# A change to a kernel

A Trainium2 kernel in Tile. Each change is traced through the code before it is run; then its result is given, and at the end why.

## The inputs

From the reference program:

~~~python
D_MODEL = 1024
BATCH = 1
SEQ = 1024
DEPTH = 1
MEM_LEN = 256
SSM_WIDTH = D_MODEL // 2
SSM_GROUP = 16
SSM_GROUPS = SSM_WIDTH // SSM_GROUP
SSM_STATE = 64
SSM_LOG_STEP_MIN = math.log(1e-3)
SSM_LOG_STEP_MAX = math.log(1e-1)
GLA_WIDTH = D_MODEL - SSM_WIDTH
GLA_HEADS = 4
GLA_DV = GLA_WIDTH // GLA_HEADS
GLA_DK = GLA_DV // 2
GLA_KEY_WIDTH = GLA_HEADS * GLA_DK
GLA_GATE_RANK = 16
GLA_TAU = 16.0
GLA_CHUNK = 16
MIX_WIDTH = SSM_WIDTH + GLA_WIDTH
IN_COLS = SSM_WIDTH + 2 * GLA_KEY_WIDTH + 2 * GLA_WIDTH + GLA_GATE_RANK
MEM_HEADS = 4
MEM_HEAD_DIM = D_MODEL // MEM_HEADS
D_FF = 4 * D_MODEL
DN_ALPHA = (2.0 * DEPTH) ** 0.25
DN_BETA = (8.0 * DEPTH) ** -0.25
LN_EPS = 1e-5
kernel_name = "hybrid_s5_gla_memxattn_deepnorm"
~~~

The reference program's inputs, by name, type and shape:

~~~text
x: float32 [1, 1024, 1024]
mem: float32 [1, 256, 1024]
emb_ln_g: float32 [1024]
emb_ln_b: float32 [1024]
mem_ln_g: float32 [1024]
mem_ln_b: float32 [1024]
w_in: float32 [1, 1024, 2064]
ssm_lam_re: float32 [1, 32, 64]
ssm_lam_im: float32 [1, 32, 64]
ssm_log_step: float32 [1, 32]
ssm_b_re: float32 [1, 32, 64, 16]
ssm_b_im: float32 [1, 32, 64, 16]
ssm_c_re: float32 [1, 32, 16, 64]
ssm_c_im: float32 [1, 32, 16, 64]
ssm_d: float32 [1, 32, 16]
w_glu: float32 [1, 512, 512]
b_glu: float32 [1, 512]
w_gate_up: float32 [1, 16, 256]
b_gate: float32 [1, 256]
gla_norm_g: float32 [1, 512]
w_out: float32 [1, 1024, 1024]
ln1_g: float32 [1, 1024]
ln1_b: float32 [1, 1024]
w_mq: float32 [1, 1024, 1024]
w_mkv: float32 [1, 1024, 2048]
w_mo: float32 [1, 1024, 1024]
ln2_g: float32 [1, 1024]
ln2_b: float32 [1, 1024]
w_ff1: float32 [1, 1024, 4096]
w_ff2: float32 [1, 4096, 1024]
ln3_g: float32 [1, 1024]
ln3_b: float32 [1, 1024]
~~~

## The kernel

This version passes the check below. Parts that the changes do not touch are left out, as marked.

~~~python
from contextlib import ExitStack, contextmanager
import concourse.bass as bass
import concourse.tile as tile
from concourse import mybir
from concourse._compat import with_exitstack
F32 = mybir.dt.float32
F32R = mybir.dt.float32r
I32 = mybir.dt.int32
U8 = mybir.dt.uint8
AF = mybir.ActivationFunctionType
ALU = mybir.AluOpType
AX = mybir.AxisListType
PSUM = bass.MemoryType.PSUM
DRAM = bass.MemoryType.DRAM
P = 128
D = 1024
SEQ = 1024
NT = SEQ // P
MEM = 256
NG = 32
NJ = NG // 2
SH = 16
T = 8
EPS = 1e-5
ALPHA = 2.0 ** 0.25
TAU = 16.0
LEVELS = (1, 2, 4, 8, 16, 32, 64)
MAGIC = 12582912.0
FP = 30
FA = 2.6
FB = 4
FT = 4
LIGHT = 191
MT = 64
ML = 15
GE = 2.6
GA = 8.0
MW = 3
MV0 = 3
MO0 = 2
MWR = 4
MWU = 7
MQK = 3
MVV = 11
MW1 = 3
MV1 = 3
MO1 = 3
MQ0 = 255
ON = 206
MWA = 15
LAGO = 3
MWS = 11
MW0 = 13
MD = 255
MU1 = 89
LEADU = 4
EDGE = 8
RE = 160
OE = 16
PP = 0
# ... lines 61 to 68 left out
TE = 1
CM = 255
GLN = 53
KE = 32
GD = (0,)
GB = 5.0
GC = 15
# ... lines 76 to 84 left out
):
    nc = tc.nc
    V = nc.vector
    A = nc.scalar
    G = nc.gpsimd
    PE = nc.tensor
# ... lines 91 to 93 left out
    NGRP = 16
    dram = ctx.enter_context(tc.tile_pool(name="dram", bufs=1, space=DRAM))
    h0_d = dram.tile([SEQ, D], F32, name="h0_d")
    u_d = dram.tile([512, T, P], F32, name="u_d")
    y_d = dram.tile([512, T, P], F32, name="y_d")
    gk_d = dram.tile([P, 2, SEQ], F32, name="gk_d")
    v_d = dram.tile([SEQ, 512], F32, name="v_d")
    sr_d = dram.tile([SEQ, 512], F32, name="sr_d")
    a_d = dram.tile([D, D], F32, name="a_d")
    vw_d = dram.tile([D, D], F32, name="vw_d")
    g_d = dram.tile([7, NGRP, P, 512], F32, name="g_d")
    p1_d = dram.tile([EDGE, P, 512], F32, name="p1_d")
    taps_d = dram.tile([NJ // 2, SH, 2, 2, 2 * P], F32, name="taps_d")
    const = ctx.enter_context(tc.tile_pool(name="const", bufs=1))
    small = ctx.enter_context(tc.tile_pool(name="small", bufs=4))
    rowp = ctx.enter_context(tc.tile_pool(name="rowp", bufs=1))
    rawp = ctx.enter_context(tc.tile_pool(name="rawp", bufs=4))
    wp = ctx.enter_context(tc.tile_pool(name="wp", bufs=5))
    arena = ctx.enter_context(tc.tile_pool(name="arena", bufs=9))
    stage = ctx.enter_context(tc.tile_pool(name="stage", bufs=2))
    psp = ctx.enter_context(tc.tile_pool(name="psp", bufs=2, space=PSUM))
    def slot(name, shape, dtype=F32):
        return arena.tile(shape, dtype, tag="s", name=name)
    def bank(tag="d", shape=(P, 512)):
        return psp.tile(list(shape), F32, tag=tag, bufs={"d": 3, "s": 3, "g": 2}[tag], name="ps_" + tag)
    def traced(e):
        return next(i for i in reversed(nc.cur_bb.bb.instructions) if i.engine == e.engine)
    @contextmanager
    def behind(*ins):
        with ExitStack() as z:
            for i in ins or (traced(V),):
                z.enter_context(tc.issue_after(i))
            yield
    def ts(e, o, i, s1, s2=None, op0=ALU.mult, op1=None):
        if s2 is None:
            e.tensor_scalar(out=o, in0=i, scalar1=s1, scalar2=None, op0=op0)
        else:
            e.tensor_scalar(out=o, in0=i, scalar1=s1, scalar2=s2, op0=op0, op1=op1)
    def tt(e, o, a, b, op):
        e.tensor_tensor(out=o, in0=a, in1=b, op=op)
    def stt(e, o, a, s, b, op0, op1):
        e.scalar_tensor_tensor(out=o, in0=a, scalar=s, in1=b, op0=op0, op1=op1)
    def act(o, i, f=AF.Copy, **kw):
        A.activation(out=o, in_=i, func=f, **kw)
    def split(hi, lo, src, scale=None, e=nc.vector):
        if scale is None:
            act(hi, src)
            tt(e, lo, src, hi.bitcast(F32), ALU.subtract)
        else:
            act(hi, src, scale=scale)
            stt(V, lo, src, scale, hi.bitcast(F32), ALU.mult, ALU.subtract)
    P3 = ((0, 0), (0, 1), (1, 0))
    def mm3(o, lhs, rhs, first, last, more=False):
        for n, (i, j) in enumerate(P3):
            PE.matmul(o, lhs(i), rhs(j), start=first and n == 0, stop=last and n == 2, skip_group_check=more)
    def rsqrt1(y, v, eps, t):
        vh, w = t[:, 0:1], t[:, 1:2]
        ts(V, vh, v, eps, -0.5, ALU.add, ALU.mult)
        ts(V, y.bitcast(I32), vh.bitcast(I32), -0.5, 1597463007.0 - 2.0 ** 30 - 2.0 ** 22, ALU.mult, ALU.add)
        for _ in range(3):
            stt(V, w, y, vh, y, ALU.mult, ALU.mult)
            stt(V, y, w, 1.5, y, ALU.add, ALU.mult)
    def rsqrt_n(y, v, eps, t):
        n = y.shape[1]
        vh, w = t[:, 0:n], t[:, n:2 * n]
        ts(V, vh, v, eps, -0.5, ALU.add, ALU.mult)
        ts(V, y.bitcast(I32), vh.bitcast(I32), -0.5, 1597463007.0 - 2.0 ** 30 - 2.0 ** 22, ALU.mult, ALU.add)
        for _ in range(3):
            tt(V, w, y, y, ALU.mult)
            tt(V, w, w, vh, ALU.mult)
            stt(V, y, w, 1.5, y, ALU.add, ALU.mult)
    ident = const.tile([P, P], F32, name="ident")
    G.memset(ident, 0.0)
    G.affine_select(out=ident, in_=ident, compare_op=ALU.not_equal, fill=1.0, base=0,
                    pattern=[[-1, P]], channel_multiplier=1)
    def eng(bits, i):
        return V if bits >> i & 1 else G
    def weight(src, shape, e=nc.vector, hl=None):
        raw = rawp.tile(shape, F32, tag="raw", name="raw")
        nc.sync.dma_start(out=raw, in_=src)
        if hl is None:
            hl = wp.tile([P, 2] + list(shape[1:]), F32R, tag="w", name="hl")
        split(hl[:, 0], hl[:, 1], raw, e=e)
        return hl
    def wcols(src, k0, c0, e=nc.vector, hl=None):
        return weight(src[k0 * P:(k0 + 2) * P, c0:c0 + 512].rearrange("(k p) n -> p k n", p=P), [P, 2, 512], e, hl)
    def ln_rows(g, b):
        r = rowp.tile([P, 2, D], F32, tag="row", name="row")
        for i, v in enumerate((g, b)):
            if len(v.shape) == 1:
                v = v.rearrange("(o n) -> o n", o=1)
            nc.sync.dma_start(out=r[:, i, :], in_=v.to_broadcast([P, D]))
        return r
    def norm_stats(xt, st=None):
        mv = small.tile([P, 2], F32, tag="mv", name="mv")
        tq = small.tile([P, 4], F32, tag="tq", name="tq")
        half_done = st is not None
        if not half_done:
            st = small.tile([P, 2, 6], F32, tag="st", name="st")
        for i in range(1 if half_done else 0, 2):
            V.bn_stats(out=st[:, i, :], in_=xt[:, i * 512:(i + 1) * 512])
        V.bn_aggr(out=mv, in_=st)
        rsqrt1(tq[:, 0:1], mv[:, 1:2], EPS, tq[:, 1:3])
        return mv, tq
# ... lines 198 to 214 left out
    def transposes(src_ap, dst):
        for b in range(2):
            pt = bank("s", (P, 4, P))
            for j in range(4):
                PE.transpose(pt[:, j, :], src_ap(4 * b + j), ident)
            hi, lo = dst(b)
            split(hi, lo, pt)
    act(small.tile([P, 1], F32, tag="sm2", name="a0"), ident[:, 0:1], AF.Tanh)
    mrow = slot("mrow", [P, 4, D])
    mnT = slot("mnT", [P, 2, 8, MEM], F32R)
    prm_s = slot("prm", [P, 4096])
# ... lines 226 to 254 left out
    lst = const.tile([P, 2], F32, name="lst")
# ... lines 256 to 259 left out
    G.tensor_copy(out=pm[64:80, :].rearrange("j (g p) -> j g p", g=2),
                  in_=lst[64:80, :].unsqueeze(2).to_broadcast([16, 2, 64]))
# ... lines 262 to 266 left out
    def h0(k, hl):
        return h0T[k // 4][hl][:, k % 4, :]
    class Filler:
        def __init__(self, *streams):
            self.streams = list(streams)
        def __iter__(self):
            for z in self.streams:
                yield from z
        def run(self, us=1e9):
            while us > 0 and self.streams:
                c = next(self.streams[0], None)
                if c is None:
                    self.streams.pop(0)
                else:
                    us -= c
    def alternate(*streams):
        streams = [(iter(z), n) for z, n in streams]
        while streams:
            for z in list(streams):
                for _ in range(z[1]):
                    c = next(z[0], None)
                    if c is None:
                        streams.remove(z)
                        break
                    yield c
    def mem_w(c0):
        bits = {0: MW, D: MV0}.get(c0, MV1 if c0 >= D else MW1)
        return [weight(w_mkv[kk * 512:(kk + 1) * 512, c0:c0 + 256].rearrange("(k p) n -> p k n", p=P), [P, 4, 256],
                       eng(bits, kk))
                for kk in range(2)]
    def mem_proj(ws):
        ps = bank("d", (P, 2, MEM))
        for dk in range(2):
            for k in range(8):
                mm3(ps[:, dk, :], lambda i: ws[k // 4][:, i, k % 4, dk * P:(dk + 1) * P],
                    lambda j: mnT[:, j, k, :], k == 0, k == 7)
            yield 2.6
        o = stage.tile([P, 2, 2, MEM], F32R, tag="kv", bufs=1, name="kvT")
        split(o[:, 0], o[:, 1], ps)
        return o
    def mem_load(h):
        ws = mem_w(h * 256)
        raws = []
        for ch in range(2):
            raw = rawp.tile([P, 4, 256], F32, tag="raw", name="wq")
            nc.sync.dma_start(out=raw, in_=w_mq[ch * 512:(ch + 1) * 512, h * 256:(h + 1) * 256]
                              .rearrange("(k p) n -> p k n", p=P))
            raws.append(raw)
        return ws, raws
    def mem_wqT(raw, tag):
        wq = wp.tile([P, 2, 2, 512], F32R, tag="w", name="wqT")
        for dk in range(2):
            ps = bank(tag, (P, 4, P))
            for ck in range(4):
                PE.transpose(ps[:, ck, :], raw[:, ck, dk * P:(dk + 1) * P], ident)
            split(wq[:, 0, dk, :], wq[:, 1, dk, :], ps.rearrange("p a c -> p (a c)"))
        return wq
    def mem_stream(heads, tag, room=None):
        nxt = mem_load(heads[0])
        yield 0
        for h in heads:
# ... lines 328 to 334 left out
            for r0 in range(0, D, 256):
# ... lines 336 to 341 left out
                st = stage.tile([P, 2, MEM], F32, tag="rt", bufs=3, name="ast")
# ... lines 343 to 352 left out
            for n in range(2):
                for mt in range(2):
# ... lines 355 to 359 left out
                    st = (prm_s[:, z:z + 512] if room is not None and z
                          else stage.tile([P, 512], F32, tag="rt", bufs=3, name="vst"))
# ... lines 362 to 365 left out
    def z_block(w, tok, t, epi):
        po = bank()
        for k in range(8):
            mm3(po, lambda i: tok(h0(k, i), t), lambda j: w[k // 2][:, j, k % 2, :], k == 0, k == 7)
        epi(t, po)
    def z_tm(w, tok, epi):
        for t in range(NT):
            z_block(w, tok, t, epi)
    def tok_block(ap, t):
        return ap[:, t * P:(t + 1) * P]
    def tok_stride(ap, t):
        return ap.rearrange("p (c t) -> p t c", t=T)[:, t, :]
    def load_x(tk):
        nc.sync.dma_start(out=xs[tk // 4][:, tk % 4, :], in_=x[tk * P:(tk + 1) * P, :])
# ... lines 380 to 395 left out
    def r_epi(t, po):
        th_ = stage.tile([P, 512], F32, tag="rt", bufs=3, name="rt")
        act(th_, po, AF.Tanh, scale=0.5)
        if srs:
            srs.pop()()
        stt(V, th_, th_, 1.0, po, ALU.add, ALU.mult)
        tt(eng(RE, t), th_, th_, ng, ALU.mult)
        srs.append(lambda: nc.scalar.dma_start(out=sr_d[t * P:(t + 1) * P, :], in_=th_))
    def embed(tk):
        xt = xs[tk // 4][:, tk % 4, :]
        layer_norm(xt, rows, LIGHT >> tk & 1)
        transposes(lambda k: xt[:, k * P:(k + 1) * P],
                   lambda b: tuple(h0T[b][hl][:, :, tk * P:(tk + 1) * P] for hl in range(2)))
        nc.scalar.dma_start(out=h0_d[tk * P:(tk + 1) * P, :], in_=xt)
    bglu = const.tile([P, 4], F32, name="bglu")
    bgate = const.tile([P, 2], F32, name="bgate")
    for tk in range(3):
        embed(tk)
        load_x(tk + 4)
        if tk == PP:
            pps = bank("g")
            PE.transpose(pps[:, 0:P], pm, ident)
            act(prm_s[:, 0:96], pps[:, 0:96])
            act(bglu, pps[:, 96:100], scale=0.5)
            act(bgate, pps[:, 100:102])
            cps = bank("g", (P, 2, 4, 64))
            for ri in range(2):
                for i in range(4):
                    for g in range(2):
                        PE.matmul(cps[64 * g:64 * g + 64, ri, i, :], cn[:, ri, i, :],
                                  ident.rearrange("p (j g h) -> p g j h", g=2, h=SH)[:, g], start=True, stop=True)
            act(prm_s[:, 2432:2944], cps.rearrange("p r i n -> p (r i n)"))
        if tk:
            z_block(wr, tok_block, tk - 1, r_epi)
    scr = prm_s[:, 0:1024].rearrange("p (a j) -> p a j", j=NJ)
    scr_n = [0]
    def pt(n=1):
        i = scr_n[0]
        scr_n[0] += n
        return scr[:, i, :] if n == 1 else scr[:, i:i + n, :]
    e = V
    prm = pt(6)
    lr, li, ls = prm[:, 0, :], prm[:, 2, :], prm[:, 4, :]
    cst = prm_s[:, 2432:2944]
    for tk in range(3, NT):
        embed(tk)
        if tk == 3:
            load_x(7)
        z_block(wr, tok_block, tk - 1, r_epi)
    wup = [prm_s[0:32, z:z + P] for z in (2304, 3968)]
    for a in range(2):
        for r in range(2):
            nc.sync.dma_start(out=wup[a][16 * r:16 * r + 16, :], in_=w_gate_up[:, a * P:(a + 1) * P])
    wg_raw = prm_s[:, 1664:1792].rearrange("p (k n) -> p k n", n=16)
    nc.sync.dma_start(out=wg_raw, in_=w_in[:, 2048:2064].rearrange("(k p) n -> p k n", p=P))
    wg = stage.tile([P, 8, 32], F32R, tag="cn", bufs=1, name="wg")
    split(wg[:, :, 0:16], wg[:, :, 16:32], wg_raw)
    glr = [prm_s[0:32, z:z + 512] for z in (1792, 3456)]
    for th in range(2):
        po = bank()
# ... lines 456 to 460 left out
    z_block(wr, tok_block, NT - 1, r_epi)
    wu = [wcols(w_in, 2 * kp, 0, eng(MWU, kp)) for kp in range(4)]
    split_u = traced(V)
    srs.pop()()
    def gate(th, a):
        po = bank("s")
        PE.matmul(po, wup[a], glr[th], start=True, stop=True)
        t1, t2 = (stage.tile([P, 512], F32, tag="rt", bufs=3, name="gst") for _ in range(2))
        act(t1, po, AF.Abs, bias=bgate[:, a:a + 1])
        act(t1, t1, AF.Exp, scale=-1.0)
        act(t1, t1, AF.Ln, bias=1.0)
        ts(V, t2, po, bgate[:, a:a + 1], 0.0, ALU.add, ALU.min)
        tt(V, t2, t2, t1, ALU.subtract)
        nc.sync.dma_start(out=gk_d[:, a, th * 512:(th + 1) * 512], in_=t2)
    gates = [(th, a) for th in range(2) for a in range(2)]
    par = rowp.tile([P, 2352], F32, tag="row", name="par")
    par_n = [0]
    def keep(*dims):
        n = 1
        for d in dims:
            n *= d
        o = par_n[0]
        par_n[0] += n
        names = "abcd"[:len(dims)]
        return par[:, o:o + n].rearrange("p (" + " ".join(names) + ") -> p " + " ".join(names),
                                         **dict(zip(names, dims)))
    C2 = keep(2, NJ, SH)
    V.tensor_copy(C2.rearrange("p r j h -> p (r j h)"), cst)
    Dt, ED = pt(), keep(NJ, SH)
    for gl in range(2):
        pr_ = slice(64 * gl, 64 * gl + SH)
        nc.sync.dma_start(out=Dt[pr_], in_=ssm_d[0].rearrange("(j g) h -> g h j", g=2)[gl])
        tt(G, ED[pr_], ident[pr_, pr_].unsqueeze(1).to_broadcast([SH, NJ, SH]),
           Dt[pr_].unsqueeze(2).to_broadcast([SH, NJ, SH]), ALU.mult)
    LOG2E, LN2H, LN2L = 1.4426950408889634, 0.693359375, -2.12194440e-4
    etmp = [pt() for _ in range(6)]
    def exp_parts(z):
        zc, n, r, em, sc, kk = etmp
        ex, ex1 = pt(), pt()
        ts(e, zc, z, 88.0, -90.0, ALU.min, ALU.max)
        ts(e, n, zc, LOG2E, MAGIC, ALU.mult, ALU.add)
        ts(e, n, n, MAGIC, op0=ALU.subtract)
        stt(e, r, n, -LN2H, zc, ALU.mult, ALU.add)
        stt(e, r, n, -LN2L, r, ALU.mult, ALU.add)
        ts(e, em, r, 1.0 / 5040)
        for c in (1.0 / 720, 1.0 / 120, 1.0 / 24, 1.0 / 6, 0.5, 1.0):
            stt(e, em, em, c, r, ALU.add, ALU.mult)
        ts(e, kk, n, 127.0, 0.0, ALU.add, ALU.max)
        ts(e, sc.bitcast(I32), kk, 8388608.0)
        stt(e, ex, em, 1.0, sc, ALU.add, ALU.mult)
        tt(e, em, em, sc, ALU.mult)
        stt(e, ex1, sc, -1.0, em, ALU.add, ALU.add)
        return ex, ex1
    def cmul(e, o_re, o_im, a_re, a_im, b_re, b_im, t):
        tt(e, o_re, a_re, b_re, ALU.mult)
        tt(e, t, a_im, b_im, ALU.mult)
        tt(e, o_re, o_re, t, ALU.subtract)
        tt(e, o_im, a_re, b_im, ALU.mult)
        tt(e, t, a_im, b_re, ALU.mult)
        tt(e, o_im, o_im, t, ALU.add)
    step, _ = exp_parts(ls)
    zre, zim = pt(), pt()
    tt(e, zre, lr, step, ALU.mult)
    tt(e, zim, li, step, ALU.mult)
    mag, mag1 = exp_parts(zre)
    kk, hh, x2, sn, cm1, cs = (pt() for _ in range(6))
    ts(e, kk, zim, 0.15915494309189535, MAGIC, ALU.mult, ALU.add)
    ts(e, kk, kk, MAGIC, op0=ALU.subtract)
    src = zim
    for c in (6.28125, 0.0019350051879882812, 3.0199159819e-07):
        stt(e, hh, kk, -c, src, ALU.mult, ALU.add)
        src = hh
    ts(e, hh, hh, 0.5)
    tt(e, x2, hh, hh, ALU.mult)
    f = [1.0]
    for i in range(1, 18):
        f.append(f[-1] * i)
    ts(e, sn, x2, -1.0 / f[15])
    for i, sg in ((13, 1), (11, -1), (9, 1), (7, -1), (5, 1), (3, -1)):
        stt(e, sn, sn, sg / f[i], x2, ALU.add, ALU.mult)
    stt(e, sn, sn, 1.0, hh, ALU.add, ALU.mult)
    ts(e, cs, x2, 1.0 / f[16])
    for i, sg in ((14, -1), (12, 1), (10, -1), (8, 1), (6, -1), (4, 1), (2, -1)):
        stt(e, cs, cs, sg / f[i], x2, ALU.add, ALU.mult)
    ts(e, cs, cs, 1.0, op0=ALU.add)
    stt(e, cm1, sn, -2.0, sn, ALU.mult, ALU.mult)
    stt(e, sn, sn, 2.0, cs, ALU.mult, ALU.mult)
    ts(e, cs, cm1, 1.0, op0=ALU.add)
    pw = keep(2, 9, NJ)
    tw = pt(4)
    G.memset(pw[:, 0, 0, :], 1.0)
    G.memset(pw[:, 1, 0, :], 0.0)
    tt(e, pw[:, 0, 1, :], mag, cs, ALU.mult)
    tt(e, pw[:, 1, 1, :], mag, sn, ALU.mult)
    n = 1
    while n < 8:
        bc = [pw[:, r, n, :].unsqueeze(1).to_broadcast([P, n, NJ]) for r in range(2)]
        cmul(e, pw[:, 0, n + 1:2 * n + 1, :], pw[:, 1, n + 1:2 * n + 1, :],
             pw[:, 0, 1:n + 1, :], pw[:, 1, 1:n + 1, :], bc[0], bc[1], tw[:, 0:n, :])
        n *= 2
    m8 = keep(NJ)
    tt(e, m8, mag, mag, ALU.mult)
    tt(e, m8, m8, m8, ALU.mult)
    tt(e, m8, m8, m8, ALU.mult)
    pr, pi_ = cs, sn
    for i in range(3):
        o = (pt(), pt())
        cmul(e, o[0], o[1], pr, pi_, pr, pi_, tw[:, 0, :])
        pr, pi_ = o
    E0 = keep(2, 16, NJ)
    E1 = keep(2, 8, NJ)
    te = pt(8)
    for Et, cnt in ((E0, 16), (E1, 8)):
        G.memset(Et[:, 0, 0, :], 1.0)
        G.memset(Et[:, 1, 0, :], 0.0)
        n = 1
        while n < cnt:
            bc = [z.unsqueeze(1).to_broadcast([P, n, NJ]) for z in (pr, pi_)]
            cmul(e, Et[:, 0, n:2 * n, :], Et[:, 1, n:2 * n, :], Et[:, 0, 0:n, :], Et[:, 1, 0:n, :],
                 bc[0], bc[1], te[:, 0:n, :])
            o = (pt(), pt())
            cmul(e, o[0], o[1], pr, pi_, pr, pi_, tw[:, 0, :])
            pr, pi_ = o
            n *= 2
    order = ExitStack()
    order.enter_context(behind(split_u))
    nre, den, fre, fim = (pt() for _ in range(4))
    tt(e, nre, mag1, cs, ALU.mult)
    tt(e, nre, nre, cm1, ALU.add)
    tt(e, den, lr, lr, ALU.mult)
    tt(e, fre, li, li, ALU.mult)
    tt(e, den, den, fre, ALU.add)
    V.reciprocal(den, den)
    aim = pw[:, 1, 1, :]
    tt(e, fre, nre, lr, ALU.mult)
    tt(e, hh, aim, li, ALU.mult)
    tt(e, fre, fre, hh, ALU.add)
    tt(e, fre, fre, den, ALU.mult)
    tt(e, fim, aim, lr, ALU.mult)
    tt(e, hh, nre, li, ALU.mult)
    tt(e, fim, fim, hh, ALU.subtract)
    tt(e, fim, fim, den, ALU.mult)
    Bb = keep(2, NJ, SH)
    b2 = prm_s[:, 1024:1792].rearrange("p (r j h) -> p r j h", r=3, j=NJ)
    for ri, b in enumerate((ssm_b_re, ssm_b_im)):
        nc.sync.dma_start(out=b2[:, ri], in_=b[0].rearrange("(j g) p h -> (g p) j h", g=2))
    cmul(G, Bb[:, 0], Bb[:, 1], b2[:, 0], b2[:, 1], fre.unsqueeze(2).to_broadcast([P, NJ, SH]),
         fim.unsqueeze(2).to_broadcast([P, NJ, SH]), b2[:, 2])
    mask = const.tile([P, 5, 64], U8, name="mask")
    mk = prm_s[:, 0:5 * P].rearrange("p (a t) -> p a t", a=5)
    ii, jj, xf, gt, ge = (mk[:, i, :] for i in range(5))
    ii, jj = ii.bitcast(I32), jj.bitcast(I32)
    G.iota(ii, pattern=[[1, P]], base=0, channel_multiplier=0)
    G.iota(jj, pattern=[[0, P]], base=0, channel_multiplier=1)
    tt(V, gt, ii, jj, ALU.is_gt)
    tt(V, ii, ii, jj, ALU.bitwise_xor)
    tt(V, xf, ii, gt, ALU.mult)
    def right(ap, s, two):
        return ap.rearrange("p (n w s) -> p n w s", w=2, s=s)[:, :, two, :]
    for li, s in enumerate(LEVELS[:5]):
        ts(V, ge, xf, float(s), op0=ALU.is_ge)
        stt(V, mask[:, li, :].rearrange("p (n s) -> p n s", s=s), right(xf, s, 1), float(2 * s),
            right(ge, s, 1), ALU.is_lt, ALU.mult)
    NB = 2
    class Batch:
        def __init__(self, bt):
            self.bt = bt
            sa = slot("s5", [P, 4096])
            def region(o, pat, **kw):
                n = 1
                for v in kw.values():
                    n *= v
                return sa[:, o:o + n].rearrange(pat, **kw)
            self.uT = region(0, "p (g c) -> p g c", g=2 * NB, c=P)
            self.Mt = region(512, "p (g j n) -> p g j n", j=NB, g=2, n=P)
            self.Wt = region(1024, "p (r j n) -> p r j n", r=2, j=NB, n=P)
            self.wtmp = region(1536, "p (r j n) -> p r j n", r=2, j=NB, n=P)
            self.S = region(1024, "p (r j c) -> p r j c", r=2, j=NB, c=P)
            self.rot = region(2048, "p (r j c) -> p r j c", r=2, j=NB, c=P)
            self.rs = region(2560, "p (r j c) -> p r j c", r=2, j=NB, c=P)
            self.Vt = region(3072, "p (r j t h) -> p r j t h", r=2, j=NB, t=9, h=SH)
            self.tmp = region(3648, "p (j c) -> p j c", j=NB, c=P)
            self.tmp9 = region(0, "p (r j t h) -> p r j t h", r=2, j=NB, t=9, h=SH)
    rows2 = [slice(0, 64), slice(64, 128)]
    def s5_t0(b):
        j0 = b.bt * NB
        js = slice(j0, j0 + NB)
        def outer(e, o, w, a, m, shape, signs):
            shape = [P] + shape
            for r in range(2):
                for q in range(2):
                    tt(e, (o, w)[r][:, q], a(q ^ r).to_broadcast(shape), m(r).to_broadcast(shape), ALU.mult)
            for q in range(2):
                if signs[q]:
                    tt(e, o[:, q], o[:, q], w[:, q], signs[q])
                else:
                    stt(e, o[:, q], o[:, q], -1.0, w[:, q], ALU.mult, ALU.subtract)
        outer(V, b.Vt, b.tmp9, lambda q: C2[:, q, js, :].unsqueeze(2),
              lambda r: pw[:, r, :, js].rearrange("p t j -> p j t").unsqueeze(3), [NB, 9, SH], (ALU.subtract, None))
        w_, t_ = (z.rearrange("p r j (t h) -> p r j t h", t=T) for z in (b.wtmp, b.rs))
        outer(V, w_, t_, lambda q: Bb[:, q, js, :].unsqueeze(2),
              lambda r: pw[:, r, 0:8, js].rearrange("p t j -> p j t")[:, :, ::-1].unsqueeze(3), [NB, T, SH],
              (ALU.subtract, ALU.add))
        w_, t_ = (z.rearrange("p r j (a b) -> p r j a b", a=8) for z in (b.rot, b.S))
        outer(eng(CM, b.bt), w_, t_, lambda q: E0[:, q, :, js].rearrange("p a j -> p j a").unsqueeze(2),
              lambda r: E1[:, r, :, js].rearrange("p a j -> p j a").unsqueeze(3), [NB, 8, 16], (ALU.subtract, ALU.add))
    def s5_t1(b):
        wps = bank("g", (P, 2 * NB, P))
        for r in range(2):
            for j in range(NB):
                PE.transpose(wps[:, r * NB + j, :], b.wtmp[:, r, j, :], ident)
        act(b.Wt.rearrange("p r j n -> p (r j n)"), wps.rearrange("p a n -> p (a n)"))
    def s5_t2(b):
        j0 = b.bt * NB
        taps = b.rs.rearrange("p r j c -> p (r j c)").rearrange("p (j n) -> p j n", j=NB)
        G.memset(taps[0:80, :, 0:P], 0.0)
        tps = [bank("g", (P, NB, P)) for _ in range(2)]
        prs = [slice(64 * gl, 64 * gl + SH) for gl in range(2)]
        for j in range(NB):
            for r in range(2):
# ... lines 681 to 683 left out
        for pr_, z in zip(prs, tps):
            act(taps[pr_, :, P + SH:2 * P], z[pr_, :, SH:P])
            tt(V, taps[pr_, :, P:P + SH], z[pr_, :, 0:SH], ED[pr_, j0:j0 + NB], ALU.add)
        td = taps_d[b.bt]
        for gl in range(2):
            nc.sync.dma_start(out=td[:, gl], in_=taps[64 * gl:64 * gl + SH])
# ... lines 690 to 692 left out
    def s5_m1(b):
        for g in range(2 * NB):
            r0 = (2 * b.bt * NB + g) * SH
            nc.sync.dma_start(out=b.uT[:, g, :], in_=u_d[r0:r0 + SH].rearrange("h t c -> t h c"))
    def s5_m2(b):
        js = slice(b.bt * NB, b.bt * NB + NB)
        rs, rot, tmp, S_, w_ = b.rs, b.rot, b.tmp, b.S, b.wtmp
        bps = bank("s", (P, 2, NB, P))
        for j in range(NB):
            for gl in range(2):
                for r in range(2):
                    PE.matmul(bps[gl * 64:gl * 64 + 64, r, j, :], b.Wt[:, r, j, gl * 64:gl * 64 + 64],
                              b.uT[:, 2 * j + gl, :], start=True, stop=True)
        ro = [rot[:, r].unsqueeze(1).to_broadcast([P, 2, NB, P]) for r in range(2)]
        tt(V, rs, bps, ro[0], ALU.mult)
        tt(V, w_, bps[:, ::-1], ro[1], ALU.mult)
        tt(V, rs[:, 0], rs[:, 0], w_[:, 0], ALU.add)
        tt(V, rs[:, 1], rs[:, 1], w_[:, 1], ALU.subtract)
        act(tmp, m8[:, js].unsqueeze(2).to_broadcast([P, NB, P]))
        G.memset(tmp[:, :, 0:1], 0.0)
        for r in range(2):
# ... lines 714 to 718 left out
        tt(V, S_[:, :, :, 1:P], rs[:, :, :, 0:P - 1], ro[0], ALU.mult)
        tt(V, w_[:, :, :, 1:P], rs[:, ::-1, :, 0:P - 1], ro[1], ALU.mult)
        for r in range(2):
            tt(V, S_[:, r, :, 1:P], S_[:, r, :, 1:P], w_[:, r, :, 1:P], (ALU.subtract, ALU.add)[r])
    def s5_m3(b):
        gl1 = b.rs.rearrange("p r j c -> p (r j) c").rearrange("p (j g) c -> p j g c", g=2)
        ys = [bank("s", (P, NB, P)) for _ in range(2)]
        for j in range(NB):
            for gl in range(2):
                PE.matmul(ys[gl][:, j, :], b.Mt[:, gl, j, :], b.uT[:, 2 * j + gl, :], start=True, stop=False)
            for r in range(2):
                for gl in range(2):
                    PE.matmul(ys[gl][:, j, :], b.Vt[rows2[gl], r, j, 1:9, :].rearrange("p t h -> p (t h)"),
                              b.S[rows2[gl], r, j, :], start=False, stop=r == 1)
        for gl, yps in enumerate(ys):
            y_ = gl1[:, :, gl, :]
            act(y_, yps, AF.Square, scale=0.21145921592587034)
# ... lines 736 to 739 left out
        for g in range(2 * NB):
            r0 = (2 * b.bt * NB + g) * SH
            nc.sync.dma_start(out=y_d[r0:r0 + SH].rearrange("h t c -> t h c"), in_=gl1[:, g, :])
    NBT = NJ // NB
    bat = {}
    def s5(stage_, i):
        if i < NBT:
            if stage_ is s5_t0:
                bat[i] = Batch(i)
            stage_(bat[i])
    s5(s5_t0, 0)
    order.close()
    qk = slot("qk", [P, 4, SEQ])
    G.memset(qk[:, 0, 0:1], 0.0)
    def z_fm(w, fo, th):
        po = bank()
        for k in range(8):
            mm3(po, lambda i: w[k // 2][:, i, k % 2, fo * P:(fo + 1) * P],
                lambda j: h0(k, j)[:, th * 512:(th + 1) * 512], k == 0, k == 7)
        return po
    wgl = []
    def z_stream():
        wqk = []
        for fo in range(4):
            us = stage.tile([P, T, P], F32, tag="kv", bufs=1, name="us")
# ... lines 765 to 782 left out
        for t in range(NT):
# ... lines 784 to 788 left out
            vs = stage.tile([P, 512], F32, tag="rt", bufs=3, name="vs")
# ... lines 790 to 820 left out
    dc, o = {}, 0
    for s in LEVELS + (P,):
        w = 2 * SEQ // s
        dc[s] = g1[:, o:o + w].rearrange("p (a t) -> p a t", a=2)
        o += w
    dc_all = g1[:, 0:o]
    nc.sync.dma_start(out=dc[1], in_=gk_d)
    for s in LEVELS:
        pair = dc[s].rearrange("p a (n w) -> p a n w", w=2)
        tt(V, dc[2 * s], pair[:, :, :, 0], pair[:, :, :, 1], ALU.add)
    act(dc_all, dc_all, AF.Exp, scale=1.0 / TAU)
    dcl = const.tile([P, 2, NT], F32, name="dcl")
    G.tensor_copy(out=dcl, in_=dc[P])
# ... lines 834 to 838 left out
        def __init__(self, name):
            self.t, self.name = {}, name
        def __call__(self, kh, th):
            if (kh, th) not in self.t:
                self.t[kh, th] = slot(f"{self.name}{kh}{th}", [P, 2, 4, 512], F32R)
            return self.t[kh, th]
        def lhs(self, k, i, t):
            return self(k // 4, t // 4)[:, i, k % 4, (t % 4) * P:(t % 4 + 1) * P]
        def rhs(self, k, j, th):
            return self(k // 4, th)[:, j, k % 4, :]
        def dst(self, t):
            return lambda b: tuple(self(b, t // 4)[:, hl, :, (t % 4) * P:(t % 4 + 1) * P] for hl in range(2))
    ya = Act("y")
    def y_split(th, k):
        hi, lo = (ya(0, th)[:, i, k, :].rearrange("p (c t) -> p c t", t=T) for i in range(2))
        with behind(traced(V), traced(A)):
            split(hi, lo, Y0[:, k, :].rearrange("p (t c) -> p c t", t=T)[:, th * 64:(th + 1) * 64, :], scale=0.25)
    R = []
    def res(t):
        return R[t // 4][:, t % 4, :]
    def load_res(th):
        R.append(slot(f"R{th}", [P, 4, D]))
        for t in range(4 * th, 4 * th + 4):
            nc.sync.dma_start(out=res(t), in_=h0_d[t * P:(t + 1) * P, :])
    ys = []
    def next_y():
        if ys:
            y_split(*ys.pop(0))
    def glu_stream():
# ... lines 868 to 874 left out
        for fo in range(4):
            for th in range(2):
                cs_ = slice(th * 512, (th + 1) * 512)
                po = bank()
                for k in range(4):
# ... lines 880 to 887 left out
    def out_stream():
        while ys:
            next_y()
        load_res(1)
# ... lines 892 to 905 left out
    Q = g2.rearrange("p (a h t) -> p a h t", a=2, h=2)
    K = qk[:, 2:4, :]
    Am = g3.rearrange("p (c h t) -> p c h t", c=8, h=4)
    S = stage.tile([P, 2, P], F32, tag="cn", bufs=1, name="S")
# ... lines 910 to 912 left out
    hrow = [slice(0, 64), slice(64, 128)]
    def pick(ap, s, two):
        return ap.rearrange("p a (n w s) -> p a n w s", w=2, s=s)[:, :, :, two, :]
    def scores(c, s, po):
        for a in range(2):
            xr = Q[:, a, :, c * P:(c + 1) * P].rearrange("p h (n w s) -> p h n w s", w=2, s=s)[:, :, :, 1, :]
            PE.matmul(po[:, 2 * a:2 * a + 2], K[:, a, c * P:(c + 1) * P], xr, start=True, stop=True)
    prod = y1f[:, 0:2048].rearrange("p (a t) -> p a t", a=2)
    ones2 = const.tile([P, 4], F32, name="ones2")
# ... lines 922 to 926 left out
    def diagonal(hb):
# ... lines 928 to 937 left out
        dg = small.tile([P, 16], F32, tag="dg", bufs=2, name="dg")
        V.tensor_copy(dg, po.rearrange("p c a h -> p (c a h)"))
        tt((G, V)[hb], Am[:, 4 * hb:4 * hb + 4].rearrange("p c h t -> p (c h) t"),
           ident.unsqueeze(1).to_broadcast([P, 16, P]), dg.unsqueeze(2).to_broadcast([P, 16, P]), ALU.mult)
    def level(hb, li, s):
        if s == 64:
            ps = bank("g", (P, 2, 4, 64))
# ... lines 945 to 976 left out
    for li, s in enumerate(LEVELS):
# ... lines 978 to 983 left out
    def gla_load(tk):
        nc.sync.dma_start(out=v_[tk % 2], in_=v_d[tk * P:(tk + 1) * P, :])
        nc.sync.dma_start(out=sr_[tk % 2], in_=sr_d[tk * P:(tk + 1) * P, :])
    def gla_keys(tk):
        kp_ = bank("s", (P, 2, P))
        for a in range(2):
            PE.transpose(kp_[:, a, :], K[:, a, tk * P:(tk + 1) * P], ident)
        act(K[:, :, tk * P:(tk + 1) * P], kp_)
    def gla_chunk(tk):
# ... lines 993 to 1009 left out
        sq = small.tile([P, 12], F32, tag="sq", name="sq")
# ... lines 1011 to 1026 left out
    def gla_out(tk):
        yp = bank("s", (P, 4, P))
        for h in range(4):
            PE.transpose(yp[:, h, :], Am[:, tk, h, :], ident)
        split(*ya.dst(tk)(1), yp)
    late = []
    def flush(keep=0):
        while len(late) > keep:
            late.pop(0)()
    def block(a, w, ks, n, t, epi, lag):
        po = bank()
        for k in ks:
            mm3(po, lambda i: a.lhs(k, i, t), lambda j: w[(k - ks[0]) // 2][:, j, k % 2, :], k == ks[0], k == ks[-1])
        flush(lag - 1)
        epi(n, t, po)
    def dense(a, wsrc, epi, lag, room=(), ahead=None):
        for n in range(2):
            w = [wcols(wsrc, 2 * kp, n * 512, eng(MD, 4 * n + kp), room[kp] if n == 0 and kp < len(room) else None)
                 for kp in range(4)]
            if n and ahead:
                ahead()
            for t in range(NT):
                block(a, w, range(8), n, t, epi, lag)
    def post_norm(put, rows, scale=ALPHA, ahead=False):
        half = stage.tile([P, NT, 2, 6], F32, tag="cn", bufs=1, name="half") if ahead else None
# ... lines 1052 to 1088 left out
    def softmax_epi(n, t, po):
        sm = small.tile([P, 3, 2], F32, tag="sm", name="sm")
        V.reduce_max(out=sm[:, 0, :], in_=po.rearrange("p (h m) -> p h m", h=2), axis=AX.X)
        ts(V, sm[:, 0, :], sm[:, 0, :], -1.0 / 16.0)
        pr_ = stage.tile([P, 2, MEM], F32, tag="rt", bufs=3, name="prob")
# ... lines 1094 to 1098 left out
        def tail():
            pt_ = bank("s", (P, 4, P))
            for b in range(4):
                PE.transpose(pt_[:, b, :], pr_[:, b // 2, (b % 2) * P:(b % 2 + 1) * P], ident)
            hi, lo = pa.dst(t)(n)
            split(hi, lo, pt_)
# ... lines 1105 to 1108 left out
    def xpart(n):
        if n not in xp:
            xp[n] = slot("x" + n, [P, 2, 4, 512], F32R)
        return xp[n]
    def x_cut(n, m, src, e=nc.vector):
        split(xpart(n)[:, 0, :, m * P:(m + 1) * P], xpart(n)[:, 1, :, m * P:(m + 1) * P], src, e=e)
    def x_tile(t):
# ... lines 1116 to 1118 left out
        def turn(src):
            pt = bank("s", (P, 4, P))
            for j in range(4):
                PE.transpose(pt[:, j, :], src[:, j * P:(j + 1) * P], ident)
            return pt
# ... lines 1124 to 1127 left out
        d1, d3, d2 = (stage.tile([P, 512], F32, tag="rt", bufs=3, name="xd") for _ in range(3))
# ... lines 1129 to 1141 left out
    UP = (("a11", "b11", "g", True), ("a12", "b21", "g", False), ("s1", "t1", "s", True), ("s3", "t3", "d", False),
# ... lines 1143 to 1149 left out
    def w1_load(j):
        if j in w1r or j >= len(segs):
            return
        (g, ks), w1r[j] = segs[j], {}
        if len(ks) == 5:
            nc.sync.dma_start(out=pr1[:, g % 4], in_=p1_d[g])
        for f_ in range(1 if len(ks) == 2 else 2):
            raw = rawp.tile([P, 8, P], F32, tag="raw", name="raw")
            nc.sync.dma_start(out=raw, in_=w_ff1[:, (2 * g + f_) * P:(2 * g + f_ + 1) * P].rearrange("(k p) n -> p k n", p=P))
            for kh in range(2):
                w1r[j]["a%d%d" % (f_ + 1, kh + 1)] = raw[:, 4 * kh:4 * kh + 4, :].rearrange("p k n -> p (k n)")
# ... lines 1161 to 1175 left out
    def up_first():
        z = wp.tile([P, 2, 2, 512], F32R, tag="w", name="w1q")
        upq.extend(z[:, i] for i in range(2))
        w1_load(0)
        w1_load(1)
        for u in ups[:2]:
            w1_prep(*u)
    dense(pa, vw_d, post_norm(lambda t: x_tile(t) if t < 4 else None, ln_rows(ln2_g, ln2_b), ahead=True), LAG3, ahead=up_first)
    flush()
    for _ in range(2):
        z = wp.tile([P, 2, 2, 512], F32R, tag="w", name="w1q")
        upq += [z[:, i] for i in range(2)]
    wr_, hb_ = (wp.tile([P, 4, 512], F32, tag="w", name=n) for n in ("w1s", "hid"))
    hk_ = stage.tile([P, 2, 512], F32, tag="kv", bufs=1, name="hid")
    pr1 = rowp.tile([P, 4, 512], F32, tag="row", name="pr")
# ... lines 1191 to 1193 left out
    def hid_block():
        nblk[0] += 1
        return blocks[(nblk[0] - 1) % len(blocks)]
    DOWN = ("a11", "a12", "s4", "s1", "s2", "s3", "a22")
    hid = {}
    def hid_store(g, n):
        nc.sync.dma_start(out=g_d[DOWN.index(n), g], in_=hid[g][n])
    def relu2(o, i):
        act(o, i, AF.Relu)
        act(o, o, AF.Square)
# ... lines 1204 to 1255 left out
    NP = NGRP // 2
    NS = 7 * NP
# ... lines 1258 to 1261 left out
    def half(n, gp):
        return res_b[n][gp // 4][:, 2 * (gp % 4):2 * (gp % 4) + 2, :]
    def resident(n, gp):
        if gp % 4 == 0:
            res_b[n].append(slot(n, [P, 8, 512]))
        f_, c = {"t": (0, 0), "b12": (0, 1), "b22": (1, 1)}[n]
        nc.sync.dma_start(out=half(n, gp), in_=w2[f_][:, 2 * gp:2 * gp + 2, c * 512:(c + 1) * 512])
    def down_load(s):
        k, gp = divmod(s, NP)
        ar[s] = rawp.tile([P, 2, 512], F32, tag="raw", name="ha")
# ... lines 1272 to 1276 left out
        if k in (1, 4):
            b21[s] = rawp.tile([P, 2, 512], F32, tag="raw", name="b21")
# ... lines 1279 to 1281 left out
    def halves(hi, lo, src, e=nc.vector):
        act(hi, src)
        tt(e, lo, src, hi.bitcast(F32), ALU.subtract)
# ... lines 1285 to 1292 left out
        t_, b12, b22 = (lambda n=n: half(n, gp) for n in ("t", "b12", "b22"))
# ... lines 1294 to 1308 left out
    def quarter(q, m):
        return res(4 * q[0] + m)[:, q[1] * 512:(q[1] + 1) * 512]
# ... lines 1311 to 1332 left out
    def stats(t, n, nw=512):
        if t not in sts:
            sts[t] = small.tile([P, D // nw, 6], F32, tag="st" if nw == 512 else "st4", name="st")
        for i in range(512 // nw):
            j = n * 512 // nw + i
            V.bn_stats(out=sts[t][:, j, :], in_=res(t)[:, j * nw:(j + 1) * nw])
    def last_stats(ts_):
        n = len(ts_)
        mv = small.tile([P, 16], F32, tag="dg", bufs=2, name="mvn")[:, 0:8].rearrange("p (t c) -> p t c", c=2)
        tq = small.tile([P, 12], F32, tag="sq", name="tqn")
# ... lines 1343 to 1354 left out
    def last_norm(t, mean, rstd):
        for n in range(2):
            c = slice(n * 512, (n + 1) * 512)
            r, g_, b_ = res(t)[:, c], rows3[:, 0, c], rows3[:, 1, c]
            stt(V, r, r, mean, g_, ALU.subtract, ALU.mult)
            if t == NT - 1:
                stt(V, r, r, rstd, b_, ALU.mult, ALU.add)
            else:
                act(r, r, scale=rstd)
                tt(G, r, r, b_, ALU.add)
            nc.sync.dma_start(out=out[t * P:(t + 1) * P, c], in_=r)
    first = []
    def half_stats(m):
        with behind():
            for n in range(2):
                stats(m, n)
            if m == 3:
                first.extend(last_stats(range(4)))
    def norm_half():
        with behind():
            last_norm(*first.pop(0))
    nl, npr = [0], [0]
    def down_ahead(load, prep):
        while nl[0] < min(load, NS):
            down_load(nl[0])
            nl[0] += 1
        while npr[0] < min(prep, NS):
            down_prep(npr[0])
            npr[0] += 1
    edge_cells = []
    def more_cells(n):
        z = slot("cell", [P, 2, 2, 2, 512], F32R)
        more = [z[:, i] for i in range(n)]
        cells.extend(more)
        return more
    def down_first():
        more_cells(2)
        edge_cells.extend(more_cells(2))
        down_ahead(2, 2)
    nw_ = 2
    for i, (j, g, k) in enumerate(ups):
# ... lines 1396 to 1399 left out
        if i == 2 * EDGE:
            blocks += [stage.tile([P, 512], F32, tag="rt", bufs=3, name="hid") for _ in range(3)]
# ... lines 1402 to 1406 left out
    for _ in range(5):
        cells.append(wp.tile([P, 2, 2, 512], F32R, tag="w", name="cell"))
    us_ = [stage.tile([P, 512], F32, tag="rt", bufs=3, name="u") for _ in range(3)]
    us_.append(stage.tile([P, 512], F32, tag="kv", bufs=1, name="u"))
    rows3 = ln_rows(ln3_g, ln3_b)
    def steps(s, banks):
        k, gp = divmod(s, NP)
        a = ac[s]
        for g in range(2):
            b = (bc_[s] if k < 6 else last_b[gp // 2][:, gp % 2])[:, :, g]
            for m, c, w, po in banks:
                mm3(po, lambda i: a[:, i, g, m * P:(m + 1) * P], lambda j: b[:, j, c:c + w],
                    gp == 0 and g == 0, gp == NP - 1 and g == 1)
# ... lines 1420 to 1435 left out
    def last_half(m):
        nw = 256 if m == 3 else 512
        stats(4 + m, 1, nw)
# ... lines 1439 to 1457 left out
_INS = ['x', 'mem', 'emb_ln_g', 'emb_ln_b', 'mem_ln_g', 'mem_ln_b', 'w_in', 'ssm_lam_re', 'ssm_lam_im',
# ... lines 1459 to 1461 left out
_OUTS = [((1, 1024, 1024), 'float32')]
def kernel(**inputs):
# ... lines 1464 to 1470 left out
    for name in _INS:
# ... lines 1472 to 1475 left out
        args.append(nc.dram_tensor(f"in_{name}_dram", a.shape, _mybir.dt.from_np(a.dtype), kind="ExternalInput").ap())
    for i, (shape, dtype) in enumerate(_OUTS):
        dt = _mybir.dt.from_np(_np.dtype(dtype))
        args.append(nc.dram_tensor(f"out_{i}_dram", shape, dt, kind="ExternalOutput").ap())
# ... lines 1480 to 1485 left out
~~~

## The check

Each version is built for the chip and then run in the instruction-level simulator with its race detector on. The run must end, and the outputs must be finite and agree with the reference within bounds. A version can fail by a data race, a semaphore race, a deadlock, NaN or inf, wrong values, a read of memory that it has not written, or a refusal by the build. The simulator fills memory that was never written with NaN and refuses most reads of bytes that still belong to an earlier tile. Tile gives a tile its slot at its first write; tiles of one tag take their slots in the order in which the code first writes them, while other ready work may be reordered; a deadlock over slots is found when the kernel is built. The race detector takes semaphore waits and drains, with what follows from them, as order. Queue order serves between TensorE's matmuls and transposes, except in the row-tile case below; on another engine it does not order a compute instruction's write after an earlier compute instruction's read, whatever the distance. It also counts as data races, when nothing orders them, two engines on one PSUM bank and 32-partition quadrant, reads included; two matmuls from different row tiles of one tiling mode into one bank and quadrant; and two Pool instructions in which different Q7 cores both read or both write the same 16 partitions, the cores being counted from each operand's start partition. A wait on an engine's compute instruction covers its earlier compute instructions. Most reads of SBUF or PSUM bytes last written under another tensor's name are refused, padding included.

## Change 1, to the kernel above

~~~diff
--- before.py
+++ after.py
@@ -30,16 +30,16 @@
 FA = 2.6
 FB = 4
 FT = 4
-LIGHT = 191
+LIGHT = 0
 MT = 64
 ML = 15
 GE = 2.6
 GA = 8.0
 MW = 3
 MV0 = 3
-MO0 = 2
-MWR = 4
-MWU = 7
+MO0 = 3
+MWR = 15
+MWU = 15
 MQK = 3
 MVV = 11
 MW1 = 3
@@ -558,30 +558,6 @@
         cmul(e, pw[:, 0, n + 1:2 * n + 1, :], pw[:, 1, n + 1:2 * n + 1, :],
              pw[:, 0, 1:n + 1, :], pw[:, 1, 1:n + 1, :], bc[0], bc[1], tw[:, 0:n, :])
         n *= 2
-    m8 = keep(NJ)
-    tt(e, m8, mag, mag, ALU.mult)
-    tt(e, m8, m8, m8, ALU.mult)
-    tt(e, m8, m8, m8, ALU.mult)
-    pr, pi_ = cs, sn
-    for i in range(3):
-        o = (pt(), pt())
-        cmul(e, o[0], o[1], pr, pi_, pr, pi_, tw[:, 0, :])
-        pr, pi_ = o
-    E0 = keep(2, 16, NJ)
-    E1 = keep(2, 8, NJ)
-    te = pt(8)
-    for Et, cnt in ((E0, 16), (E1, 8)):
-        G.memset(Et[:, 0, 0, :], 1.0)
-        G.memset(Et[:, 1, 0, :], 0.0)
-        n = 1
-        while n < cnt:
-            bc = [z.unsqueeze(1).to_broadcast([P, n, NJ]) for z in (pr, pi_)]
-            cmul(e, Et[:, 0, n:2 * n, :], Et[:, 1, n:2 * n, :], Et[:, 0, 0:n, :], Et[:, 1, 0:n, :],
-                 bc[0], bc[1], te[:, 0:n, :])
-            o = (pt(), pt())
-            cmul(e, o[0], o[1], pr, pi_, pr, pi_, tw[:, 0, :])
-            pr, pi_ = o
-            n *= 2
     order = ExitStack()
     order.enter_context(behind(split_u))
     nre, den, fre, fim = (pt() for _ in range(4))
@@ -606,21 +582,6 @@
         nc.sync.dma_start(out=b2[:, ri], in_=b[0].rearrange("(j g) p h -> (g p) j h", g=2))
     cmul(G, Bb[:, 0], Bb[:, 1], b2[:, 0], b2[:, 1], fre.unsqueeze(2).to_broadcast([P, NJ, SH]),
          fim.unsqueeze(2).to_broadcast([P, NJ, SH]), b2[:, 2])
-    mask = const.tile([P, 5, 64], U8, name="mask")
-    mk = prm_s[:, 0:5 * P].rearrange("p (a t) -> p a t", a=5)
-    ii, jj, xf, gt, ge = (mk[:, i, :] for i in range(5))
-    ii, jj = ii.bitcast(I32), jj.bitcast(I32)
-    G.iota(ii, pattern=[[1, P]], base=0, channel_multiplier=0)
-    G.iota(jj, pattern=[[0, P]], base=0, channel_multiplier=1)
-    tt(V, gt, ii, jj, ALU.is_gt)
-    tt(V, ii, ii, jj, ALU.bitwise_xor)
-    tt(V, xf, ii, gt, ALU.mult)
-    def right(ap, s, two):
-        return ap.rearrange("p (n w s) -> p n w s", w=2, s=s)[:, :, two, :]
-    for li, s in enumerate(LEVELS[:5]):
-        ts(V, ge, xf, float(s), op0=ALU.is_ge)
-        stt(V, mask[:, li, :].rearrange("p (n s) -> p n s", s=s), right(xf, s, 1), float(2 * s),
-            right(ge, s, 1), ALU.is_lt, ALU.mult)
     NB = 2
     class Batch:
         def __init__(self, bt):
@@ -639,29 +600,34 @@
             self.rot = region(2048, "p (r j c) -> p r j c", r=2, j=NB, c=P)
             self.rs = region(2560, "p (r j c) -> p r j c", r=2, j=NB, c=P)
             self.Vt = region(3072, "p (r j t h) -> p r j t h", r=2, j=NB, t=9, h=SH)
+            self.rt = region(512, "p (r j c) -> p r j c", r=2, j=NB, c=P)
             self.tmp = region(3648, "p (j c) -> p j c", j=NB, c=P)
             self.tmp9 = region(0, "p (r j t h) -> p r j t h", r=2, j=NB, t=9, h=SH)
     rows2 = [slice(0, 64), slice(64, 128)]
+    def outer(e, o, w, a, m, shape, signs):
+        shape = [P] + shape
+        for r in range(2):
+            for q in range(2):
+                tt(e, (o, w)[r][:, q], a(q ^ r).to_broadcast(shape), m(r).to_broadcast(shape), ALU.mult)
+        for q in range(2):
+            if signs[q]:
+                tt(e, o[:, q], o[:, q], w[:, q], signs[q])
+            else:
+                stt(e, o[:, q], o[:, q], -1.0, w[:, q], ALU.mult, ALU.subtract)
     def s5_t0(b):
         j0 = b.bt * NB
         js = slice(j0, j0 + NB)
-        def outer(e, o, w, a, m, shape, signs):
-            shape = [P] + shape
-            for r in range(2):
-                for q in range(2):
-                    tt(e, (o, w)[r][:, q], a(q ^ r).to_broadcast(shape), m(r).to_broadcast(shape), ALU.mult)
-            for q in range(2):
-                if signs[q]:
-                    tt(e, o[:, q], o[:, q], w[:, q], signs[q])
-                else:
-                    stt(e, o[:, q], o[:, q], -1.0, w[:, q], ALU.mult, ALU.subtract)
         outer(V, b.Vt, b.tmp9, lambda q: C2[:, q, js, :].unsqueeze(2),
               lambda r: pw[:, r, :, js].rearrange("p t j -> p j t").unsqueeze(3), [NB, 9, SH], (ALU.subtract, None))
         w_, t_ = (z.rearrange("p r j (t h) -> p r j t h", t=T) for z in (b.wtmp, b.rs))
         outer(V, w_, t_, lambda q: Bb[:, q, js, :].unsqueeze(2),
               lambda r: pw[:, r, 0:8, js].rearrange("p t j -> p j t")[:, :, ::-1].unsqueeze(3), [NB, T, SH],
               (ALU.subtract, ALU.add))
-        w_, t_ = (z.rearrange("p r j (a b) -> p r j a b", a=8) for z in (b.rot, b.S))
+        if b.bt:
+            s5_r0(b)
+    def s5_r0(b):
+        js = slice(b.bt * NB, b.bt * NB + NB)
+        w_, t_ = (z.rearrange("p r j (a b) -> p r j a b", a=8) for z in (b.rot, b.rt))
         outer(eng(CM, b.bt), w_, t_, lambda q: E0[:, q, :, js].rearrange("p a j -> p j a").unsqueeze(2),
               lambda r: E1[:, r, :, js].rearrange("p a j -> p j a").unsqueeze(3), [NB, 8, 16], (ALU.subtract, ALU.add))
     def s5_t1(b):
@@ -748,7 +714,47 @@
                 bat[i] = Batch(i)
             stage_(bat[i])
     s5(s5_t0, 0)
+    m8 = keep(NJ)
+    tt(e, m8, mag, mag, ALU.mult)
+    tt(e, m8, m8, m8, ALU.mult)
+    tt(e, m8, m8, m8, ALU.mult)
+    pr, pi_ = cs, sn
+    for i in range(3):
+        o = (pt(), pt())
+        cmul(e, o[0], o[1], pr, pi_, pr, pi_, tw[:, 0, :])
+        pr, pi_ = o
+    E0 = keep(2, 16, NJ)
+    E1 = keep(2, 8, NJ)
+    te = pt(8)
+    for Et, cnt in ((E0, 16), (E1, 8)):
+        G.memset(Et[:, 0, 0, :], 1.0)
+        G.memset(Et[:, 1, 0, :], 0.0)
+        n = 1
+        while n < cnt:
+            bc = [z.unsqueeze(1).to_broadcast([P, n, NJ]) for z in (pr, pi_)]
+            cmul(e, Et[:, 0, n:2 * n, :], Et[:, 1, n:2 * n, :], Et[:, 0, 0:n, :], Et[:, 1, 0:n, :],
+                 bc[0], bc[1], te[:, 0:n, :])
+            o = (pt(), pt())
+            cmul(e, o[0], o[1], pr, pi_, pr, pi_, tw[:, 0, :])
+            pr, pi_ = o
+            n *= 2
+    s5_r0(bat[0])
     order.close()
+    mask = const.tile([P, 5, 64], U8, name="mask")
+    mk = prm_s[:, 0:5 * P].rearrange("p (a t) -> p a t", a=5)
+    ii, jj, xf, gt, ge = (mk[:, i, :] for i in range(5))
+    ii, jj = ii.bitcast(I32), jj.bitcast(I32)
+    G.iota(ii, pattern=[[1, P]], base=0, channel_multiplier=0)
+    G.iota(jj, pattern=[[0, P]], base=0, channel_multiplier=1)
+    tt(V, gt, ii, jj, ALU.is_gt)
+    tt(V, ii, ii, jj, ALU.bitwise_xor)
+    tt(V, xf, ii, gt, ALU.mult)
+    def right(ap, s, two):
+        return ap.rearrange("p (n w s) -> p n w s", w=2, s=s)[:, :, two, :]
+    for li, s in enumerate(LEVELS[:5]):
+        ts(V, ge, xf, float(s), op0=ALU.is_ge)
+        stt(V, mask[:, li, :].rearrange("p (n s) -> p n s", s=s), right(xf, s, 1), float(2 * s),
+            right(ge, s, 1), ALU.is_lt, ALU.mult)
     qk = slot("qk", [P, 4, SEQ])
     G.memset(qk[:, 0, 0:1], 0.0)
     def z_fm(w, fo, th):
~~~

### Trace

1. The diff, hunk by hunk.
 - Constants: LIGHT 191→0, MO0 2→3, MWR 4→15, MWU 7→15. These choose engines for layer norms and weight splits.
 - Removal of the `m8`/`E0`/`E1` block after `pw`. It touches `scr` rows of `prm_s` through `pt`, and `par` through `keep`.
 - Removal of the mask block (const tile `mask`, scratch `prm_s[:, 0:640]`, helper `right`).
 - `Batch` gains `rt`, region 512..1023 of the s5 slot. `outer` is hoisted, and the rotation table moves to `s5_r0` with scratch `rt` instead of `S`.
 - The `m8`/`E0`/`E1` block returns after `s5(s5_t0, 0)`, followed by `s5_r0(bat[0])`, `order.close()` and the mask block.

2. Constants. `eng(15, kp)` is V for kp 0..3. With MWU 7, kp=3 went to G. `split` with `e=V` issues `tt(V, lo, src, hi.bitcast(F32), ALU.subtract)`, all in SBUF, legal on VectorE. MWR and MO0 are read in lines left out, but `eng` yields only V or G, and a weight split is legal on V. `layer_norm` is left out; the bits of 191 have bit 6 clear, so the argument 0 already ran for tk=6. The remaining tiles take a path that is already in use.

3. `split_u = traced(V)` now names the subtraction of kp=3 instead of kp=2. Could that close a cycle? Pool `wp` has five slots: four for `wr` (the four `w[k // 2]` of `z_block`), one for wu0, and wu1..wu3 need three `wr` slots back. Those come back after the matmuls of `z_block(wr, tok_block, NT - 1, r_epi)`, which is traced before `wu`. Those matmuls need h0T from `embed(7)` and a "d" bank, evicted by epilogues also traced earlier. None needs an instruction traced inside `behind(split_u)`. The edges run from later V work back to `split_u` only, so no cycle exists.

4. Scratch rows. `scr` holds 64 rows of 16. Before the moved block: prm 6, Dt 1 (7), etmp 6 (13), two results of the first `exp_parts` (15), zre and zim (17), mag and mag1 (19), six trig rows (25), tw 4 (29). Now nre, den, fre, fim take rows 29..32 (33). Then three squarings take 6 (39), te takes 8 (47), E0's n=1,2,4,8 take 8 (55), and E1's n=1,2,4 take 6 (61). The sum is 61, within 64 and equal to the earlier total.

5. `par` holds 2352 columns: C2 512, ED 256 (768), pw 288 (1056), Bb 512 (1568), m8 16 (1584), E0 512 (2096), E1 256 (2352). Only the order of Bb against m8/E0/E1 has changed; the end is exactly 2352.

6. Are the inputs of the moved chain still intact? It reads `mag`, `cs`, `sn` and `tw`. Between the old and the new place, the code writes nre, den, fre, fim, `hh`, Bb, `b2` and the s5 slot. `hh` is a row of its own in `(pt() for _ in range(6))`, and the chain never reads it. `b2` is `prm_s[:, 1024:1792]`, beyond `scr`. `s5_t0` writes only `sa` regions. So `mag`, `cs` and `sn` keep their values. The chain uses `pr, pi_ = cs, sn` without writing to them, since each `o` is a fresh `pt()` pair.

7. Python names. `li` is rebound by `for li, s in enumerate(LEVELS[:5])`, now later than every `tt(e, ..., li, ...)` of the fre/fim block. `s5_t0` for batch 0 runs before `E0` exists; does it reach it? `if b.bt:` is false for bt=0, so `s5_r0` is not entered. `s5_r0` is a closure, and `E0`, `E1` are bound by the time of `s5_r0(bat[0])`. For bt 1..7 `s5_t0` calls it directly. `right` and `mask` are bound before the later streams and `level`. `outer` takes all its operands as parameters, so hoisting does not alter what it captures.

8. Mask scratch. `mk` covers columns 0..639, i.e. rows 0..39. Formerly fre and fim lay at rows 59..60; now they are rows 31 and 32: columns 496..511 inside `gt` and 512..527 inside `ge`. Can V overwrite them while G still reads them in `cmul(G, Bb...)`? These are accesses of one tile `prm_s`, whose WAR dependencies Tile tracks and turns into waits. The rows of `cs`, `sn`, `mag`, `tw` and the first squaring results also lie under `mk`; the same tracking holds V's writes of `xf`, `gt` and `ge` until the chain's V reads finish. Leaving `order` frees the mask's V instructions from the `split_u` edge, but these data edges remain.

9. `rt`: 2·2·128 = 512 floats at 512..1023, the bytes of `Mt` exactly. It also meets `tmp9`, 576 floats at 0..575, in 512..575. In `s5_t0`, `tmp9` is written and read by V for `Vt`, and V later writes `rt`. The WAR is on one engine, and queue order on V alone would not suffice; the two are overlapping views of one tile `sa`, so the dependency is tracked. Such reuse of a view is carried the same way by `tmp9` under `uT`.

10. Does any use of `Mt` precede `s5_r0`? `Mt` is read by `s5_m3`; its fill is in the left-out tail of `s5_t2`, a later stage than `s5_t0` of that batch. Batch 0's `s5_r0` is traced immediately after its `s5_t0`, before any stream. For the rest it is inside `s5_t0`. `uT` (0..511) does not meet `rt`. The writes and reads are under the single name s5.

11. Does anything depend on `S` having been the scratch? `S` and `Wt` share 1024..1535, and `s5_t1` rewrites all 512 with `act(b.Wt...)`. So whatever `S` held after `s5_t0` was lost already. Columns 1..127 of `S` are written in `s5_m2`; column 0 lies in a left-out part, but it never could come from the scratch.

12. Contents of `rs`, `wtmp` and `rot`: in `outer` with `b.rot` and `b.rt`, each half is fully written for r=0 (into o) and r=1 (into w) before the combining `tt`. `[NB, 8, 16]` is 256 per q, two q's fill 512. No unwritten byte is read. `E0` and `E1` are complete: E0 index 0 by memset, then 1, 2..3, 4..7, 8..15; E1 up to 7. The memsets on G of `par` columns have no earlier accessor.

13. Engines. CM=255 gives V for batches 0..7. The added V work has no PSUM operand. Starts are partition 0 throughout, so two SBUF inputs share a start quadrant, which the Trainium skill's VectorE page asks for. On G, iota after the `Bb` `cmul` works with full 128 partitions, so each core stays on its own 16.

14. Slots. Arena tag "s": s5 batch 0 is still first written before `qk`. `mask` is a const tile of its own name. The tags "w", "row" and "raw" keep their order of first write. Nothing new waits for a slot.

15. Weighing: no fault was met. The riskiest new access is the scratch `rt` over `Mt` and the tail of `tmp9`, closed by `self.rt = region(512, ...)` being a view of the single tile `sa`, with `Mt` filled only at a later stage. Next is fre/fim under `mk`, closed by the shared tile `prm_s`. Residual doubt lies in left-out lines that use LIGHT, MO0 and MWR. The forecast is a pass.

Verdict before the run: it passes the check (chance of passing: 88 in 100).

### Result

The version passed the check. It also gave the right result on a Trainium2 chip.

## Why change 1 passed

A near version produced NaN or inf:

~~~text
NonfiniteError: par_1089 has 1392 nonfinite elements, 33.984375%
~~~

From that version to this one:

~~~diff
--- before.py
+++ after.py
@@ -583,19 +583,4 @@
     cmul(G, Bb[:, 0], Bb[:, 1], b2[:, 0], b2[:, 1], fre.unsqueeze(2).to_broadcast([P, NJ, SH]),
          fim.unsqueeze(2).to_broadcast([P, NJ, SH]), b2[:, 2])
-    mask = const.tile([P, 5, 64], U8, name="mask")
-    mk = prm_s[:, 0:5 * P].rearrange("p (a t) -> p a t", a=5)
-    ii, jj, xf, gt, ge = (mk[:, i, :] for i in range(5))
-    ii, jj = ii.bitcast(I32), jj.bitcast(I32)
-    G.iota(ii, pattern=[[1, P]], base=0, channel_multiplier=0)
-    G.iota(jj, pattern=[[0, P]], base=0, channel_multiplier=1)
-    tt(V, gt, ii, jj, ALU.is_gt)
-    tt(V, ii, ii, jj, ALU.bitwise_xor)
-    tt(V, xf, ii, gt, ALU.mult)
-    def right(ap, s, two):
-        return ap.rearrange("p (n w s) -> p n w s", w=2, s=s)[:, :, two, :]
-    for li, s in enumerate(LEVELS[:5]):
-        ts(V, ge, xf, float(s), op0=ALU.is_ge)
-        stt(V, mask[:, li, :].rearrange("p (n s) -> p n s", s=s), right(xf, s, 1), float(2 * s),
-            right(ge, s, 1), ALU.is_lt, ALU.mult)
     NB = 2
     class Batch:
@@ -756,4 +741,19 @@
     s5_r0(bat[0])
     order.close()
+    mask = const.tile([P, 5, 64], U8, name="mask")
+    mk = prm_s[:, 0:5 * P].rearrange("p (a t) -> p a t", a=5)
+    ii, jj, xf, gt, ge = (mk[:, i, :] for i in range(5))
+    ii, jj = ii.bitcast(I32), jj.bitcast(I32)
+    G.iota(ii, pattern=[[1, P]], base=0, channel_multiplier=0)
+    G.iota(jj, pattern=[[0, P]], base=0, channel_multiplier=1)
+    tt(V, gt, ii, jj, ALU.is_gt)
+    tt(V, ii, ii, jj, ALU.bitwise_xor)
+    tt(V, xf, ii, gt, ALU.mult)
+    def right(ap, s, two):
+        return ap.rearrange("p (n w s) -> p n w s", w=2, s=s)[:, :, two, :]
+    for li, s in enumerate(LEVELS[:5]):
+        ts(V, ge, xf, float(s), op0=ALU.is_ge)
+        stt(V, mask[:, li, :].rearrange("p (n s) -> p n s", s=s), right(xf, s, 1), float(2 * s),
+            right(ge, s, 1), ALU.is_lt, ALU.mult)
     qk = slot("qk", [P, 4, SEQ])
     G.memset(qk[:, 0, 0:1], 0.0)
~~~

The delicate place is the order of the mask block and the moved `m8`/`E0`/`E1` chain. `mk = prm_s[:, 0:5 * P]` covers columns 0..639, which are `scr` rows 0..39. The chain still needs `mag` (row 17), `sn` (row 22) and `cs` (row 24); `tw` (rows 25..28) is only its scratch, written before it is read. In this version the mask follows `s5_r0(bat[0])` and `order.close()`, so those rows are dead when `tt(V, gt, ...)` and `tt(V, xf, ...)` overwrite them. Tile's tracking of the one tile `prm_s` keeps that traced order.

The near version traced the mask first. Tracking then ordered the overwrites before the chain's reads: `mag` and `sn` became parts of `xf` (integers up to 127) and `cs` part of `gt` (0 or 1). The three squarings stay in range (127^8 is below 1e17), but the higher powers built from them for `E0` overflow fp32. The message names `par`, and 1392 elements being 33.984375% means 4096 elements in all, which is 128 × 2 × 16, the size of an `n = 2` write of `cmul` into `Et`. That this is the exact write is likely; the message does not name it. The rule comes from the code: a scratch view may be reused only after its last traced reader.

The trace in hindsight. Step 8 decided it: it sets `cs`, `sn`, `mag` and `tw` under `mk` and has the mask's writes wait for the chain's reads; step 6 shows the inputs untouched until then. Recounts agree: 61 of 64 scratch rows, 2352 `par` columns, `fre` and `fim` at rows 31 and 32. Step 10 is wrong on one point: batch 0's `s5_r0` is not traced immediately after its `s5_t0`, since the moved `m8`/`E0`/`E1` chain stands between them; that chain touches no `sa` region, so the step's conclusion holds. Step 15 ranks `rt` over `Mt` first, while the near run broke on the `prm_s` overlap. Steps 2 and 10 rested on left-out lines (`layer_norm`, uses of `MWR` and `MO0`, the tail of `s5_t2`); the pass settles these doubts for the check.

To carry over. When a block that computes in shared scratch is moved past another user of the same columns, list each value the moved block still reads and check that the other user's writes are traced after its last read; dependency tracking preserves the written order, not the intended value.
